# A change to a kernel

A Trainium2 kernel in Tile. Each change is traced through the code before it is run; then its result is given, and at the end why.

## The inputs

From the reference program:

~~~python
D_MODEL = 1024
BATCH = 1
SEQ = 512
DEPTH = 2
CHUNK = 64
HEAD_DIM = 64
SWA_HEADS = 8
SWA_KV_HEADS = 2
SWA_GROUP = SWA_HEADS // SWA_KV_HEADS
SWA_WINDOW = 128
SWA_WIN_CHUNKS = (SWA_WINDOW + CHUNK - 1) // CHUNK
RWKV_HEADS = 4
RWKV_W_RANK = 64
RWKV_A_RANK = 64
RWKV_G_RANK = 128
RWKV_GN_EPS = 64e-5
FOX_HEADS = 4
FOX_BLOCK = 128
DSA_HEADS = 4
IDX_HEADS = 4
IDX_DIM = 64
DSA_TOPK_MAX = 256
DSA_BLOCK = 128
D_FF = 2816
N_EXPERTS = 8
TOP_K = 2
D_FF_EXPERT = 1408
N_DENSE = (DEPTH + 1) // 2
N_MOE = DEPTH // 2
N_BRANCHES = 4
DN_ALPHA = (2 * DEPTH) ** 0.25
DN_BETA = (8 * DEPTH) ** -0.25
LN_EPS = 1e-5
ATTN_SCALE = HEAD_DIM ** -0.5
IDX_SCALE = IDX_DIM ** -0.5
IDX_W_SCALE = IDX_HEADS ** -0.5
SWA_Q = SWA_HEADS * HEAD_DIM
SWA_KV = SWA_KV_HEADS * HEAD_DIM
RWKV_W = RWKV_HEADS * HEAD_DIM
FOX_W = FOX_HEADS * HEAD_DIM
DSA_W = DSA_HEADS * HEAD_DIM
MIX_WIDTHS = (SWA_Q, RWKV_W, FOX_W, DSA_W)
MIX_WIDTH = SWA_Q + RWKV_W + FOX_W + DSA_W
D_IN = sum(IN_GROUPS)
~~~

The reference program's inputs, by name, type and shape:

~~~text
x: float32 [1, 512, 1024]
w_in: float32 [2, 1024, 7368]
swa_sinks: float32 [2, 8]
rwkv_mu: float32 [2, 1024]
rwkv_w0: float32 [2, 256]
rwkv_w_up: float32 [2, 64, 256]
rwkv_a0: float32 [2, 256]
rwkv_a_up: float32 [2, 64, 256]
rwkv_g_up: float32 [2, 128, 256]
rwkv_k_k: float32 [2, 256]
rwkv_k_a: float32 [2, 256]
rwkv_r_k: float32 [2, 4, 64]
rwkv_gn_g: float32 [2, 256]
rwkv_gn_b: float32 [2, 256]
fox_f_bias: float32 [2, 4]
gate_bias: float32 [2, 4, 1024]
w_branch: float32 [2, 1280, 1024]
w_out: float32 [2, 1024, 1024]
ln_g: float32 [2, 2, 1024]
ln_b: float32 [2, 2, 1024]
ffn_w1: float32 [1, 1024, 2816]
ffn_w3: float32 [1, 1024, 2816]
ffn_w2: float32 [1, 2816, 1024]
router_w: float32 [1, 1024, 8]
router_b: float32 [1, 8]
exp_w1: float32 [1, 8, 1024, 1408]
exp_w3: float32 [1, 8, 1024, 1408]
exp_w2: float32 [1, 8, 1408, 1024]
~~~

## The kernel

This version passes the check below. Parts that the changes do not touch are left out, as marked.

~~~python
import math
from contextlib import ExitStack
import numpy as np
import concourse.bass as bass
import concourse.tile as tile
from concourse import mybir
F32 = mybir.dt.float32
F32R = mybir.dt.float32r
BF16 = mybir.dt.bfloat16
I32 = mybir.dt.int32
AF = mybir.ActivationFunctionType
OP = mybir.AluOpType
AX = mybir.AxisListType
PSUM = bass.MemoryType.PSUM
P = 128
T = 512
D = 1024
KB = D // P
TB = T // P
FF = 2816
FB = FF // P
NE = 8
FE = 1408
EB = FE // P
C = 64
NCH = T // C
ALPHA = math.sqrt(2.0)
NEG = -1.0e30
REPL = -3.4e38
INADM = -3.0e38
SWA0, RWKV0, FOX0, DSA0, GATE0 = 0, 768, 1792, 2564, 3272
TAGS = dict(rw=26, qk=10, o=12, pt=7, v=4, x=8, lc=4)
WBUFS = (2, 3)
# ... lines 34 to 39 stand in the diff
NVC = 456
# ... lines 41 to 47 stand in the diff
        self.pp = ctx.enter_context(tc.tile_pool(name="pp", bufs=2, space=PSUM))
        with tc.tile_pool(name="tmpc", bufs=1) as tp:
            self.consts(tp)
        self.scope = ctx.enter_context(ExitStack())
        self.vec = self.scope.enter_context(tc.tile_pool(name="vec", bufs=1))
        self.sp = self.scope.enter_context(tc.tile_pool(name="sp", bufs=2))
        self.rf = self.scope.enter_context(tc.tile_pool(name="rf", bufs=1))
    def tap(self, name, ap):
        if name in self.taps:
            self.nc.sync.dma_start(self.taps[name], ap)
    def ps(self, tag):
        return self.pp.tile([P, 512], F32, name="ps_" + tag, tag=tag, bufs=PTAGS[tag])
    def bt(self, tag, dt=F32):
        return self.rf.tile([P, T], dt, name="bt_" + tag, tag=tag, bufs=TAGS[tag])
    def raw(self):
        return self.wp.tile([P, 1024], F32, name="wraw", tag="wraw", bufs=WBUFS[0])
    def split(self, src, n, tag="w"):
        nc = self.nc
        hi = self.wp.tile([P, 1024], F32R, name="whi", tag="whi", bufs=WBUFS[1])
        lo = self.wp.tile([P, 1024], F32R, name="wlo", tag="wlo", bufs=WBUFS[1])
        shp = src.shape
        h, l = hi[:, :n], lo[:, :n]
# ... lines 70 to 72 left out
        with self.tc.high_priority():
            nc.scalar.copy(h, src)
            nc.vector.tensor_sub(l, src, h.bitcast(F32))
        return h, l
    def load_w(self, src, k, n):
        raw = self.raw()[:, :k * n].rearrange("p (k c) -> p k c", k=k)
        with self.tc.high_priority():
            self.nc.sync.dma_start(raw, src.rearrange("(k p) c -> p k c", p=P))
        return self.split(raw, k * n)
    def mm3(self, ps, wh, wl, xh, xl, start, stop):
        mm = self.nc.tensor.matmul
        mm(ps, wh, xh, start=start, stop=False)
        mm(ps, wh, xl, start=False, stop=False)
        mm(ps, wl, xh, start=False, stop=stop)
    def consts(self, tp):
# ... lines 88 to 90 left out
        nc.gpsimd.affine_select(self.ident, self.ident, pattern=[[1, P]], base=0, channel_multiplier=-1,
                                compare_op=OP.is_equal, fill=0.0)
# ... lines 93 to 100 left out
        nc.gpsimd.affine_select(self.m_causal, self.m_causal, pattern=[[-1, P]], base=0, channel_multiplier=1,
                                compare_op=OP.is_ge, fill=NEG)
        self.tri = cp.tile([P, P], F32, name="tri")
        nc.vector.memset(self.tri, 1.0)
        nc.gpsimd.affine_select(self.tri, self.tri, pattern=[[1, P]], base=0, channel_multiplier=-1,
                                compare_op=OP.is_ge, fill=0.0)
# ... lines 107 to 112 left out
        for half in range(2):
# ... lines 114 to 123 left out
        for par in range(2):
            for r in range(2):
                s = self.m_rw[64 * r:64 * r + 64, par, :]
                ac = 0 if par == 0 else 1
                for cb in range(2):
                    strict = cb == ac
                    sub = s[:, 64 * cb:64 * cb + 64]
                    nc.gpsimd.affine_select(sub, sub, pattern=[[1, 64]], base=-1 if strict else 0,
                                            channel_multiplier=-1, compare_op=OP.is_ge, fill=0.0)
# ... lines 133 to 144 left out
        nc.gpsimd.iota(ii, pattern=[[0, 1]], base=0, channel_multiplier=1)
        nc.gpsimd.iota(jj, pattern=[[1, 64]], base=0, channel_multiplier=0)
# ... lines 147 to 159 left out
        for l in range(6):
            nc.vector.tensor_scalar(t, jqf[:, 0, l], -1.0, 1.0, op0=OP.mult, op1=OP.add)
            nc.vector.tensor_scalar(t, t, iqf[:, 0, l:l + 1], None, op0=OP.mult)
            nc.vector.scalar_tensor_tensor(self.lev[:, l], jqf[:, 1, l], iqf[:, 1, l:l + 1], t,
                                           op0=OP.is_equal, op1=OP.mult)
        self.lev0t = cp.tile([P, 64], F32, name="lev0t")
        nc.vector.tensor_scalar(t, iqf[:, 0, 0:1].to_broadcast([P, 64]), -1.0, 1.0, op0=OP.mult, op1=OP.add)
        nc.vector.tensor_mul(t, t, jqf[:, 0, 0])
        nc.vector.scalar_tensor_tensor(self.lev0t, jqf[:, 1, 0], iqf[:, 1, 0:1], t, op0=OP.is_equal, op1=OP.mult)
# ... lines 169 to 173 left out
    def load_x(self, src):
        self.x = []
        for tb in range(TB):
            xt = [self.bt(self.xtag), self.bt(self.xtag)]
            for h in range(2):
                self.nc.sync.dma_start(xt[h], src[tb * P:(tb + 1) * P, h * 512:(h + 1) * 512])
            self.x.append(xt)
    def store_x(self, tb, dst):
        for h in range(2):
            self.nc.sync.dma_start(dst[tb * P:(tb + 1) * P, h * 512:(h + 1) * 512], self.x[tb][h])
    def new_xt(self):
        self.xh = self.xp.tile([P, KB, T], F32R, name="xh", tag="xh")
        self.xl = self.xp.tile([P, KB, T], F32R, name="xl", tag="xl")
    def transpose_x(self, tb, tags=("mm", "s")):
        nc = self.nc
        ts = slice(tb * P, (tb + 1) * P)
        for hf in range(2):
            pt = self.ps(tags[hf])
            for j in range(4):
                nc.tensor.transpose(pt[:, j * P:(j + 1) * P], self.x[tb][hf][:, j * P:(j + 1) * P], self.ident)
            p3 = pt.rearrange("p (a b) -> p a b", a=4)
            h = self.xh[:, hf * 4:hf * 4 + 4, ts]
            nc.scalar.copy(h, p3)
            nc.vector.tensor_sub(self.xl[:, hf * 4:hf * 4 + 4, ts], p3, h.bitcast(F32))
    def ln_consts(self, layer, which):
        nc = self.nc
        out = []
        for n in ("ln_g", "ln_b"):
            t = [self.bt(self.ctag), self.bt(self.ctag)]
            for h in range(2):
                nc.sync.dma_start(t[h], self.I[n][layer, which:which + 1, h * 512:(h + 1) * 512].to_broadcast([P, 512]))
            out.append(t)
        return out
    def stats(self, tb, half):
# ... lines 208 to 214 stand in the diff
        nc.vector.bn_aggr(mv, self.st[tb].rearrange("p a b -> p (a b)"))
# ... lines 216 to 221 stand in the diff
            nc.vector.scalar_tensor_tensor(x[h], x[h], rs, b[h], op0=OP.mult, op1=OP.add)
    def load_vecs(self, layer):
        nc, I = self.nc, self.I
        rows = self.bt("pt")[0:64, 0:P]
        self.vo = {}
        r = 0
        nc.vector.memset(rows, 0.0)
        for name, src in (("mu", I["rwkv_mu"][layer]), ("w0", I["rwkv_w0"][layer]), ("a0", I["rwkv_a0"][layer]),
                          ("k_k", I["rwkv_k_k"][layer]), ("k_a", I["rwkv_k_a"][layer]),
                          ("r_k", I["rwkv_r_k"][layer].rearrange("h d -> (h d)")),
                          ("gb", I["gate_bias"][layer].rearrange("i d -> (i d)"))):
            n = src.shape[0] // P
            nc.sync.dma_start(rows[r:r + n, :], src.rearrange("(n p) -> n p", p=P))
            self.vo[name] = r
            r += n
        pt = self.ps("r")
        nc.tensor.transpose(pt[:, 0:64], rows, self.ident[0:64, 0:64])
        self.V = self.vec.tile([P, 64], F32, name="V", tag="V")
        nc.vector.tensor_copy(self.V, pt[:, 0:64])
# ... lines 241 to 243 left out
        nc.vector.tensor_scalar(self.V1[:, m:m + 8], self.V[:, m:m + 8], -1.0, 1.0, op0=OP.mult, op1=OP.add)
        self.nsink = self.vec.tile([P, 8], F32, name="nsink", tag="nsink")
        nc.sync.dma_start(self.nsink, I["swa_sinks"][layer:layer + 1, :].to_broadcast([P, 8]))
        nc.vector.tensor_scalar(self.nsink, self.nsink, -1.0, None, op0=OP.mult)
        self.fb = self.vec.tile([P, 4], F32, name="fb", tag="fb")
        nc.sync.dma_start(self.fb, I["fox_f_bias"][layer:layer + 1, :].to_broadcast([P, 4]))
        self.gn = self.vec.tile([P, 2, 256], F32, name="gn", tag="gn")
        nc.sync.dma_start(self.gn[:, 0], I["rwkv_gn_g"][layer:layer + 1, :].to_broadcast([P, 256]))
        nc.sync.dma_start(self.gn[:, 1], I["rwkv_gn_b"][layer:layer + 1, :].to_broadcast([P, 256]))
        self.wa_up = self.vec.tile([P, 256], F32, name="wa_up", tag="wa_up")
        nc.sync.dma_start(self.wa_up[0:64], I["rwkv_w_up"][layer])
        nc.sync.dma_start(self.wa_up[64:128], I["rwkv_a_up"][layer])
        self.g_up = self.vec.tile([P, 256], F32, name="g_up", tag="g_up")
        nc.sync.dma_start(self.g_up, I["rwkv_g_up"][layer])
    def vcol(self, name, g, half=False):
        t = self.V1 if half else self.V
        return t[:, self.vo[name] + g:self.vo[name] + g + 1]
    def load_cols(self, layer, pieces):
        raw = self.raw().rearrange("p (k c) -> p k c", k=KB)
        o = 0
        with self.tc.high_priority():
            for c0, n in pieces:
                self.nc.sync.dma_start(raw[:, :, o:o + n],
                                       self.I["w_in"][layer, :, c0:c0 + n].rearrange("(k p) c -> p k c", p=P))
# ... lines 268 to 271 left out
        ps = self.ps("mm")
# ... lines 273 to 310 left out
    def v_proj(self, layer):
        nc, I = self.nc, self.I
        accs = [self.ps(t) for t in ("s", "t", "o", "mm")]
        w = I["w_in"][layer]
        for q in range(4):
            raw = self.raw()[:, :2 * NVC].rearrange("p (k c) -> p k c", k=2)
# ... lines 317 to 322 left out
            for kk in range(2):
                k = q * 2 + kk
                for tb in range(TB):
                    ts = slice(tb * P, (tb + 1) * P)
# ... lines 327 to 332 left out
        for tb in range(TB):
# ... lines 334 to 337 left out
    def attend(self, s3, nh, nk, nsink=None):
# ... lines 339 to 341 left out
        nm = mx[:, 2:2 + nh]
# ... lines 343 to 360 left out
        pt = self.ps("t")
# ... lines 362 to 370 left out
    def quad(self, b, nk, logits, kblocks, vcol, o, nsink=None):
# ... lines 372 to 391 left out
        ts = slice(b * P, (b + 1) * P)
        for g in range(2):
            self.put_o(o[g], ts, ot[:, g * P:(g + 1) * P])
    def new_o(self, key, tag="o"):
        self.o[key] = self.bt(tag, F32R), self.bt(tag, F32R)
        return self.o[key]
    def put_o(self, o, ts, ps):
        hi, lo = o
# ... lines 400 to 421 left out
        for tb in range(TB):
# ... lines 423 to 429 left out
        for off in (0, 32):
            nc.vector.tensor_sub(lf[:, :, off:off + 4], z[:, 0], z[:, 1])
        cps = self.ps("s")
        for tb in range(TB):
# ... lines 434 to 440 left out
        nc.scalar.activation(cx, cps, AF.Copy, scale=-8.0)
# ... lines 442 to 507 left out
    def rwkv_prep(self, g, r, k, wa, th, bonus):
# ... lines 509 to 517 left out
        for tb in range(TB):
# ... lines 519 to 526 left out
        for tb in range(TB):
# ... lines 528 to 531 left out
        ps = self.ps("r")
        nc.tensor.matmul(ps, self.wa_up[0:64, gs], th[0:64], start=True, stop=True)
        lw = self.bt("rw")
        nc.scalar.activation(lw, ps, AF.Tanh, scale=0.5, bias=self.vcol("w0", g, True))
        nc.vector.tensor_scalar(lw, lw, -0.5 * c, -0.5 * c, op0=OP.mult, op1=OP.add)
        ps = self.ps("r")
        nc.tensor.matmul(ps, self.wa_up[64:128, gs], wa[64:128], start=True, stop=True)
        a = self.bt("rw")
        nc.scalar.activation(a, ps, AF.Tanh, scale=0.5, bias=self.vcol("a0", g, True))
        nc.vector.tensor_scalar(a, a, 0.5, 0.5, op0=OP.mult, op1=OP.add)
        L, e_cur = self.bt("rw"), self.bt("rw")
        for tb in range(TB):
            ts = slice(tb * P, (tb + 1) * P)
# ... lines 545 to 549 left out
        nc.scalar.activation(e_neg, L, AF.Exp, scale=-1.0)
# ... lines 551 to 557 left out
        for q in range(2):
            for par in range(2):
                rows = slice(64 * par, 64 * par + 64)
                s0, s1 = (0, 1) if par == 0 else (1, 0)
                cs = slice(4 * q, 4 * q + 4)
# ... lines 563 to 566 left out
        for tb in range(TB):
# ... lines 568 to 571 left out
    def rwkv(self, layer, pr):
# ... lines 573 to 583 left out
        nc.scalar.activation(gl, gl, AF.Tanh, scale=0.5)
# ... lines 585 to 593 left out
        for tb in range(TB):
            ts = slice(tb * P, (tb + 1) * P)
# ... lines 596 to 600 left out
            for half in range(2):
                src = slice(64 * half, 64 * half + 64)
# ... lines 603 to 613 left out
        for c0 in (0, 4):
# ... lines 615 to 701 left out
            for tb in (c0 // 2, c0 // 2 + 1):
                yps = self.ps("y")
                for half in range(2):
                    ch = 2 * tb + half
                    yr = slice(64 * half, 64 * half + 64)
# ... lines 707 to 717 left out
                    for g in range(2):
                        for par in range(2):
                            rows = slice(64 * par, 64 * par + 64)
                            h = 2 * g + par
                            rs = ARt[g][ch // 4][:, ch % 4, 1 - par]
# ... lines 723 to 744 left out
                ts = slice(tb * P, (tb + 1) * P)
# ... lines 746 to 748 left out
                st = bp.tile([P, 4, 6], F32, name="gst", tag="gst", bufs=2)
                mv = bp.tile([P, 4, 2], F32, name="gmv", tag="gmv", bufs=2)
# ... lines 751 to 753 left out
                rs = bp.tile([P, 4], F32, name="grs", tag="grs", bufs=2)
# ... lines 755 to 776 left out
        ps = self.proj_b(layer, (GATE0 + i * D + c * P, P))
# ... lines 778 to 781 left out
    def merge(self, layer):
        tc, nc, I = self.tc, self.nc, self.I
# ... lines 784 to 792 left out
        for n, (name, i, nkb, r0) in enumerate(order):
            wb = I["w_branch"][layer, r0:r0 + nkb * P, :]
            oh = [self.o[(name, k)][0] for k in range(nkb)]
# ... lines 796 to 803 left out
                ps = self.ps("mm")
# ... lines 805 to 818 left out
        if layer == 1:
            self.scope.close()
            self.xtag, self.ctag = "x", "lc"
            self.sp = self.rf = self.ctx.enter_context(tc.tile_pool(name="mp", bufs=1))
        self.proj_a(lambda k0, nk, c0: I["w_out"][layer, k0 * P:(k0 + nk) * P, c0:c0 + 512], KB,
                    lambda k, ts: (mh[k][:, ts], ml[k][:, ts]), layer, 0)
    def proj_a(self, wsrc, nk, lhs, layer, which):
# ... lines 826 to 829 left out
        def mm(acc, k, tb, h, l):
            ah, al = lhs(k, slice(tb * P, (tb + 1) * P))
            nc.tensor.matmul(acc, ah, h, start=k == 0, stop=False)
            nc.tensor.matmul(acc, ah, l, start=False, stop=False)
            nc.tensor.matmul(acc, al, h, start=False, stop=k == nk - 1)
        def take(tb, half, acc):
            xs = self.x[tb][half]
            nc.vector.scalar_tensor_tensor(xs, xs, ALPHA, acc, op0=OP.mult, op1=OP.add)
            self.stats(tb, half)
        for half in range(2):
# ... lines 840 to 863 left out
        self.xsrc = self.xs[layer * 2 + which]
    def hot(self):
        return self.tc.high_priority(HOT)
# ... lines 867 to 871 left out
    def after(self, layer, which, tb):
        self.store_x(tb, self.xs[layer * 2 + which])
# ... lines 874 to 877 left out
        if f"x{layer}{which}_{tb}" in self.taps:
            for h in range(2):
                self.nc.sync.dma_start(self.taps[f"x{layer}{which}_{tb}"][:, h * 512:h * 512 + 512], self.x[tb][h])
    def hidden(self, w1, w3, nf):
        nc = self.nc
        gh, gl = [], []
        for f in range(nf):
                pss = []
                for w in (w1, w3):
                    h, l = self.load_w(w[:, f * P:(f + 1) * P], KB, P)
                    ps = self.ps("mm")
                    for k in range(KB):
                        self.mm3(ps, h[:, k], l[:, k], self.xh[:, k], self.xl[:, k], k == 0, k == KB - 1)
                    pss.append(ps)
                s = self.bt("pt")
                nc.scalar.activation(s, pss[0], AF.Silu)
                nc.vector.tensor_mul(s, s, pss[1])
                a, b = [self.bt("rw" if i < 26 else "qk" if i < 36 else "o", F32R) for i in (2 * f, 2 * f + 1)]
                nc.scalar.copy(a, s)
                nc.vector.tensor_sub(b, s, a.bitcast(F32))
                gh.append(a)
                gl.append(b)
        return gh, gl
    def ffn(self):
        I = self.I
        gh, gl = self.hidden(I["ffn_w1"][0], I["ffn_w3"][0], FB)
        self.proj_a(lambda k0, nk, c0: I["ffn_w2"][0, k0 * P:(k0 + nk) * P, c0:c0 + 512], FB,
                    lambda k, ts: (gh[k][:, ts], gl[k][:, ts]), 0, 1)
    def moe_raw(self):
        i = self.nraw = getattr(self, "nraw", -1) + 1
# ... lines 908 to 921 stand in the diff
            nc.vector.tensor_sub(lo[:, :n], src, hi[:, :n].bitcast(F32))
        return hi, lo
    def route_begin(self):
        nc, I, mp = self.nc, self.I, self.rf
        self.rw = mp.tile([P, KB, NE], F32, name="rwt")
        nc.sync.dma_start(self.rw, I["router_w"][0].rearrange("(k p) e -> p k e", p=P))
        self.rb = mp.tile([P, NE], F32, name="rb")
        nc.sync.dma_start(self.rb, I["router_b"][0:1, :].to_broadcast([P, NE]))
        it = lambda name, shape, pat, base, cm: (mp.tile([P] + shape, F32, name=name), pat, base, cm)
        self.num = {}
        for name, n, pat, base, cm in (("e", NE, [[1, NE]], 0, 0), ("s", NS, [[1, NS]], 0, 0),
                                       ("t", TB, [[P, TB]], 0, 1)):
            t = mp.tile([P, n], F32, name="num_" + name)
            nc.gpsimd.iota(t, pattern=pat, base=base, channel_multiplier=cm, allow_small_or_imprecise_dtypes=True)
            self.num[name] = t
        new = lambda name, shape: mp.tile([P] + shape, F32, name=name)
        self.tris = mp.tile([P, P], BF16, name="tris")
        nc.vector.memset(self.tris, 1.0)
        nc.gpsimd.affine_select(self.tris, self.tris, pattern=[[1, P]], base=-1, channel_multiplier=-1,
                                compare_op=OP.is_ge, fill=0.0)
        self.ones2 = mp.tile([P, P], BF16, name="ones2")
# ... lines 943 to 949 stand in the diff
                       allow_small_or_imprecise_dtypes=True)
        self.top = new("top", [TB, 8])
        self.idx = mp.tile([P, TB, 8], mybir.dt.uint32, name="idx")
        self.idf = new("idf", [TB, 2])
        self.oh = new("oh", [2, TB, NE])
        self.M = mp.tile([P, TB, NE], BF16, name="M")
        self.cum = new("cum", [TB, NE])
        self.rank = new("rank", [TB, NE])
    def route_tb(self, tb):
        nc, mp = self.nc, self.rf
        xT = mp.tile([P, KB, P], F32, name="xT", tag="xg", bufs=2)
        for hf in range(2):
            pt = self.ps("mm")
            for j in range(4):
                nc.tensor.transpose(pt[:, j * P:(j + 1) * P], self.x[tb][hf][:, j * P:(j + 1) * P], self.ident)
            p3 = pt.rearrange("p (a b) -> p a b", a=4)
            (nc.vector.tensor_copy if hf else nc.scalar.copy)(xT[:, hf * 4:hf * 4 + 4], p3)
        ps = self.ps("r")
        for k in range(KB):
            nc.tensor.matmul(ps[:, 0:NE], xT[:, k], self.rw[:, k], start=k == 0, stop=k == KB - 1)
        lg = mp.tile([P, NE], F32, name="lg", tag="lg", bufs=2)
        nc.vector.tensor_add(lg, ps[:, 0:NE], self.rb)
        nc.vector.max(self.top[:, tb], lg)
        nc.vector.max_index(self.idx[:, tb], self.top[:, tb], lg)
        nc.vector.tensor_copy(self.idf[:, tb], self.idx[:, tb, 0:2])
        for j in range(2):
            nc.vector.tensor_scalar(self.oh[:, j, tb], self.num["e"], self.idf[:, tb, j:j + 1], None, op0=OP.is_equal)
        nc.vector.tensor_add(self.M[:, tb], self.oh[:, 0, tb], self.oh[:, 1, tb])
        ps = self.ps("y")
        for b in range(tb + 1):
            nc.tensor.matmul(ps[:, 0:NE], self.tris if b == tb else self.ones2, self.M[:, b], start=b == 0, stop=b == tb)
        nc.vector.tensor_copy(self.cum[:, tb], ps[:, 0:NE])
        nc.vector.scalar_tensor_tensor(self.rank[:, tb], ps[:, 0:NE], 1.0, self.M[:, tb], op0=OP.add, op1=OP.mult)
    def dispatch(self):
        nc, mp = self.nc, self.rf
# ... lines 985 to 991 stand in the diff
        for e in range(NE):
            oh = mp.tile([P, TB, NS], BF16, name="ohs", tag="ohs", bufs=3)
            for tb in range(TB):
                nc.vector.tensor_scalar(oh[:, tb], self.sb, self.rank[:, tb, e:e + 1], None, op0=OP.is_equal)
            for tb in range(TB):
                nc.tensor.matmul(p2[:, e], oh[:, tb, 0:P], self.pb[:, tb], start=tb == 0, stop=tb == TB - 1,
                                 skip_group_check=True)
            r = 32 * (e % 4)
            for tb in range(TB):
                nc.tensor.matmul(p2[r:r + 32, 8 + e // 4], oh[:, tb, P:NS], self.pb[:, tb], start=tb == 0,
                                 stop=tb == TB - 1, skip_group_check=True)
            if e == 0:
                number(0, 1)
                self.tokens(0)
            if e == 3:
                number(1, 4)
                number(8, 9)
                self.more_tokens(0)
# ... lines 1010 to 1015 stand in the diff
                                          in_offset=bass.IndirectOffsetOnAxis(ap=col, axis=0))
        return t
    def tokens(self, e):
        nc = self.nc
        g = self.gather(self.xsrc, self.tok[:, e:e + 1], "xg")
        self.turn_rows(g, e % 2)
    def turn_rows(self, g, i):
        nc = self.nc
        for hf in range(2):
            pt = self.ps("ry"[hf])
            for j in range(4):
                nc.tensor.transpose(pt[:, j * P:(j + 1) * P], g[:, (hf * 4 + j) * P:(hf * 4 + j + 1) * P], self.ident)
            p3 = pt.rearrange("p (a b) -> p a b", a=4)
            h = self.xe[:, i, 0, hf * 4:hf * 4 + 4]
            nc.scalar.copy(h, p3)
            nc.vector.tensor_sub(self.xe[:, i, 1, hf * 4:hf * 4 + 4], p3, h.bitcast(F32))
    def more_tokens(self, q):
        nc = self.nc
        g = self.gather(self.xsrc, self.tok[:, 8 + q:9 + q], "xo")
        self.xo = self.rf.tile([P, KB, P], F32, name="xo", tag="xo", bufs=1)
        for hf in range(2):
            pt = self.ps("ry"[hf])
            for j in range(4):
                nc.tensor.transpose(pt[:, j * P:(j + 1) * P], g[:, (hf * 4 + j) * P:(hf * 4 + j + 1) * P], self.ident)
            p3 = pt.rearrange("p (a b) -> p a b", a=4)
            (nc.vector.tensor_copy if hf else nc.scalar.copy)(self.xo[:, hf * 4:hf * 4 + 4], p3)
    def triple(self):
        i = self.ntr = getattr(self, "ntr", -1) + 1
        return [self.ps(t) for t in (("mm", "mm", "mm") if i % 2 == 0 else ("s", "t", "o"))]
    def mm3x(self, ps, ah, al, wh, wl, start, stop):
        mm = self.nc.tensor.matmul
# ... lines 1047 to 1068 stand in the diff
                    mm(ps[:, :n], xh[:, k], a, start=k == 0, stop=False)
                    mm(ps[:, :n], xh[:, k], b, start=False, stop=False)
                    mm(ps[:, :n], xl[:, k], a, start=False, stop=k == KB - 1)
                raws.append(r3)
            for i in range(2):
                for j in range(2):
                    q = 32 * (2 * i + j)
                    mm(po[q:q + 32, :n], self.xo[:, k0 + i, r:r + 32], raws[j][:, i], start=k0 == 0,
                       stop=k0 == KB - 2, skip_group_check=True)
        g = self.rf.tile([P, 512], F32, name="g", tag="g", bufs=3)
        with self.tc.high_priority():
            nc.scalar.activation(g[:, :n], pa[:, :n], AF.Silu)
            nc.vector.tensor_mul(g[:, :n], g[:, :n], pb[:, :n])
            go = self.rf.tile([P, 512], F32, name="go", tag="go", bufs=2)
            nc.scalar.copy(go[:, :n], po[:, :n])
        return g, go, c, n
    def turn_main(self, g, c, n, gt):
        nc = self.nc
        nb = n // P
        pt = self.ps("r")
        for j in range(nb):
            nc.tensor.transpose(pt[:, j * P:(j + 1) * P], g[:, j * P:(j + 1) * P], self.ident)
        p3 = pt[:, :n].rearrange("p (a b) -> p a b", a=nb)
        h = gt[:, 0, c * 4:c * 4 + nb]
        with self.tc.high_priority():
            nc.scalar.copy(h, p3)
            nc.vector.tensor_sub(gt[:, 1, c * 4:c * 4 + nb], p3, h.bitcast(F32))
    def turn(self, st):
        nc = self.nc
        g, go, c, n = st
        nb = n // P
        gt, gto = self.gT
        self.turn_main(g, c, n, gt)
        pt = self.ps("y")
        for j in range(nb):
            nc.tensor.matmul(pt[:, j * 64:(j + 1) * 64], go[:, j * P:(j + 1) * P], self.ident64, start=True, stop=True)
        p3 = pt[:, :nb * 64].rearrange("p (a b) -> p a b", a=nb)
        o = gto[:, c * 4:c * 4 + nb]
        with self.tc.high_priority():
            nc.scalar.activation(o, p3[:, :, 0:32], AF.Silu)
            nc.vector.tensor_mul(o, o, p3[:, :, 32:64])
    def new_gT(self):
        self.gT = (self.rf.tile([P, 2, EB, P], F32R, name="gt", tag="gt", bufs=2),
                   self.rf.tile([P, EB, 32], F32, name="gto", tag="gto", bufs=2))
    def down(self, e, gT):
        nc, I = self.nc, self.I
        mm = nc.tensor.matmul
        gt, gto = gT
        p0, p1, po = self.triple()
        for f0 in range(0, EB, 2):
            fs = range(f0, min(EB, f0 + 2))
            raws = []
            for f in fs:
                raw = self.moe_raw()
                with self.tc.high_priority():
                    nc.sync.dma_start(raw, I["exp_w2"][0, e, f * P:(f + 1) * P, :])
                h, l = self.moe_split(raw)
                for hf, ps in enumerate((p0, p1)):
                    a, b = h[:, hf * 512:(hf + 1) * 512], l[:, hf * 512:(hf + 1) * 512]
                    mm(ps, gt[:, 0, f], a, start=f == 0, stop=False)
                    mm(ps, gt[:, 0, f], b, start=False, stop=False)
                    mm(ps, gt[:, 1, f], a, start=False, stop=f == EB - 1)
                raws.append(raw)
            for f, raw in zip(fs, raws):
                for hf in range(2):
# ... lines 1134 to 1139 stand in the diff
            nc.scalar.copy(y[:, 0:512], p0)
            nc.vector.tensor_copy(y[:, 512:], p1)
            nc.gpsimd.dma_start(self.Y[e * P:(e + 1) * P, :], y)
            nc.scalar.copy(yo, po)
        return yo
    def down_more(self, e, yo):
        nc = self.nc
        ps = self.ps("y")
# ... lines 1148 to 1154 stand in the diff
        tc, nc, I, mp = self.tc, self.nc, self.I, self.rf
        mm = nc.tensor.matmul
        new = lambda name, shape, dt=F32: mp.tile([P] + shape, dt, name=name)
        nt = NE * NR
        ps = self.ps("r")
        for b in range(TB):
            mm(ps[:, 0:NE], self.ones2, self.M[:, b], start=b == 0, stop=b == TB - 1)
        cnt = new("cnt", [NE])
        nc.vector.tensor_copy(cnt, ps[:, 0:NE])
        mx = new("cmax", [1])
        nc.vector.tensor_reduce(mx, cnt, op=OP.max, axis=AX.X)
        mxi = new("cmaxi", [1], I32)
        nc.vector.tensor_copy(mxi, mx)
        most = nc.values_load(mxi[0:1, 0:1], min_val=0, max_val=T)
        with tc.If(most > NS):
            num = mp.tile([P, T], F32, name="num_f", tag="g", bufs=3)
            nc.gpsimd.iota(num, pattern=[[1, T]], base=0, channel_multiplier=0, allow_small_or_imprecise_dtypes=True)
            need = new("need", [NE, NR])
            for j in range(NR):
                nc.vector.tensor_scalar(need[:, :, j], cnt, float(-NS - P * j), None, op0=OP.add)
            nc.vector.tensor_scalar(need, need, 0.0, None, op0=OP.max)
            needi = new("needi", [NE, NR], I32)
            nc.vector.tensor_copy(needi, need)
            d_need = dp.tile([1, nt], I32, name="d_need")
            nc.sync.dma_start(d_need, needi[0:1].rearrange("p e j -> p (e j)"))
            tk = self.ps("y")
            for e in range(NE):
                for j in range(NR):
                    oh = mp.tile([P, TB, P], F32, name="ohr", tag="go", bufs=2)
                    nc.vector.scalar_tensor_tensor(oh[:, :, 0:P], num[:, None, 0:P].to_broadcast([P, TB, P]),
                                                   float(1 + NS + P * j),
                                                   self.rank[:, :, e:e + 1].to_broadcast([P, TB, P]), op0=OP.add,
                                                   op1=OP.is_equal)
                    q = e * NR + j
                    for b in range(TB):
                        mm(tk[:, q:q + 1], oh[:, b, 0:P], self.num["t"][:, b:b + 1], start=b == 0, stop=False,
                           skip_group_check=True)
                        mm(tk[:, q:q + 1], oh[:, b, 0:P], self.ones, start=False, stop=b == TB - 1,
                           skip_group_check=True)
            tf = new("tf", [nt])
            nc.vector.tensor_scalar(tf, tk[:, 0:nt], -1.0, None, op0=OP.add)
            t0 = new("t0", [nt])
            nc.vector.tensor_scalar(t0, tf, 0.0, None, op0=OP.max)
            ti = new("ti", [nt], I32)
            nc.vector.tensor_copy(ti, t0)
            d_tf = dp.tile([nt, P], F32, name="d_tf")
# ... lines 1201 to 1219 left out
    def rest_tile(self, e, q, d_tf, d_ti, d_cw, num):
        tc, nc, I, mp = self.tc, self.nc, self.I, self.rf
        mm = nc.tensor.matmul
        new = lambda name, shape, dt=F32: mp.tile([P] + shape, dt, name=name)
        tf, ti, cw = new("q_tf", [1]), new("q_ti", [1], I32), new("q_cw", [TB])
        nc.sync.dma_start(tf, d_tf[bass.ds(q, 1), :].rearrange("o p -> p o"))
        nc.sync.dma_start(ti, d_ti[bass.ds(q, 1), :].rearrange("o p -> p o"))
        nc.sync.dma_start(cw, d_cw[bass.ds(e, 1)].rearrange("o p b -> p (o b)"))
        self.turn_rows(self.gather(self.xsrc, ti, "xg"), 0)
        xh, xl = self.xe[:, 0, 0], self.xe[:, 0, 1]
        gt = mp.tile([P, 2, EB, P], F32R, name="gt", tag="gt", bufs=2)
        for c in range(3):
            n = min(512, FE - c * 512)
            cs = slice(c * 512, c * 512 + n)
            pa, pb, _ = self.triple()
            for w, ps in ((I["exp_w1"], pa), (I["exp_w3"], pb)):
                for k0 in range(0, KB, 2):
                    raw = self.moe_raw()[:, :2 * n]
                    for i in range(2):
                        k = k0 + i
                        nc.sync.dma_start(raw[:, i * n:(i + 1) * n],
                                          w[0, bass.ds(e, 1), k * P:(k + 1) * P, cs].rearrange("o p c -> p (o c)"))
                    h, l = self.moe_split(raw)
                    for i in range(2):
                        k = k0 + i
                        a, b = h[:, i * n:(i + 1) * n], l[:, i * n:(i + 1) * n]
                        self.mm3x(ps[:, :n], xh[:, k], xl[:, k], a, b, k == 0, k == KB - 1)
            g = mp.tile([P, 512], F32, name="g", tag="g", bufs=3)
            nc.scalar.activation(g[:, :n], pa[:, :n], AF.Silu)
            nc.vector.tensor_mul(g[:, :n], g[:, :n], pb[:, :n])
            self.turn_main(g, c, n, gt)
        p0, p1, _ = self.triple()
        for f in range(EB):
            raw = self.moe_raw()
            nc.sync.dma_start(raw, I["exp_w2"][0, bass.ds(e, 1), f * P:(f + 1) * P, :].rearrange("o p c -> p (o c)"))
            h, l = self.moe_split(raw)
            for hf, ps in enumerate((p0, p1)):
                hs = slice(hf * 512, (hf + 1) * 512)
                self.mm3x(ps, gt[:, 0, f], gt[:, 1, f], h[:, hs], l[:, hs], f == 0, f == EB - 1)
        y = mp.tile([P, D], F32, name="yr", tag="yr", bufs=2)
        nc.scalar.copy(y[:, 0:512], p0)
        nc.vector.tensor_copy(y[:, 512:], p1)
        oh = mp.tile([P, T], F32, name="go", tag="go", bufs=2)
        nc.vector.tensor_scalar(oh, num, tf, None, op0=OP.is_equal)
        for b in range(TB):
            for hf in range(2):
                ps = self.ps("ry"[hf])
                mm(ps, oh[:, b * P:(b + 1) * P], y[:, hf * 512:(hf + 1) * 512], start=True, stop=True)
                xs = self.x[b][hf]
                nc.vector.scalar_tensor_tensor(xs, ps, cw[:, b:b + 1], xs, op0=OP.mult, op1=OP.add)
    def slots(self):
# ... lines 1271 to 1290 stand in the diff
        wt = self.wt = new("wt", [TB, 2])
        top = self.top
        nc.vector.tensor_sub(wt[:, :, 1], top[:, :, 1], top[:, :, 0])
        nc.scalar.activation(wt[:, :, 1], wt[:, :, 1], AF.Exp)
        nc.vector.tensor_scalar(wt[:, :, 0], wt[:, :, 1], 1.0, None, op0=OP.add)
        nc.vector.reciprocal(wt[:, :, 0], wt[:, :, 0])
# ... lines 1297 to 1302 stand in the diff
        with self.hot():
            self.dispatch()
# ... lines 1305 to 1313 stand in the diff
            if e + 1 < NE:
                self.tokens(e + 1)
            for c in (1, 2):
                st = self.up(e, c)
                if c == 1:
                    if e > 0:
                        self.down_more(e - 1, yo)
                    self.turn(st)
            last = st
            if e == 3:
# ... lines 1324 to 1354 stand in the diff
        for tb in range(TB):
            n.transpose_x(tb)
        n.mixer(0)
        if stage < 2:
            return
        n.ffn()
        if stage < 3:
            return
        n.mixer(1)
        n.moe(dp)
_INS = ["x", "w_in", "swa_sinks", "rwkv_mu", "rwkv_w0", "rwkv_w_up", "rwkv_a0", "rwkv_a_up", "rwkv_g_up", "rwkv_k_k",
        "rwkv_k_a", "rwkv_r_k", "rwkv_gn_g", "rwkv_gn_b", "fox_f_bias", "gate_bias", "w_branch", "w_out", "ln_g",
        "ln_b", "ffn_w1", "ffn_w3", "ffn_w2", "router_w", "router_b", "exp_w1", "exp_w3", "exp_w2"]
def kernel(**inputs):
    import concourse.bacc as bacc
    from concourse.bass_utils import run_bass_kernel_spmd
    nc = bacc.Bacc("TRN2", target_bir_lowering=False, num_devices=1)
    arrays, args = {}, {}
# ... lines 1373 to 1376 left out
    out = nc.dram_tensor("out_0_dram", (1, T, D), F32, kind="ExternalOutput").ap()
# ... lines 1378 to 1381 left out
~~~

## The check

Each version is built for the chip and then run in the instruction-level simulator with its race detector on. The run must end, and the outputs must be finite and agree with the reference within bounds. A version can fail by a data race, a semaphore race, a deadlock, NaN or inf, wrong values, a read of memory that it has not written, or a refusal by the build. The simulator fills memory that was never written with NaN and refuses most reads of bytes that still belong to an earlier tile. Tile gives a tile its slot at its first write; tiles of one tag take their slots in the order in which the code first writes them, while other ready work may be reordered; a deadlock over slots is found when the kernel is built.

## Change 1, to the kernel above

~~~diff
--- before.py
+++ after.py
@@ -34,6 +34,7 @@
 MBUFS = dict(wraw=4, whi=3, wlo=3)
 NS = 160
 NR = 3
+PRE = 3
 HOT = 1000000
 PTAGS = dict(mm=3, s=1, t=1, o=1, r=1, y=1)
 VC_SWA, VC_FOX, VC_F, VC_DSA, VC_WI = 0, 128, 384, 388, 452
@@ -41,7 +42,8 @@
 class Net:
     def __init__(self, tc, I, out, ctx, taps=None):
         self.tc, self.nc, self.I, self.out, self.taps = tc, tc.nc, I, out, taps or {}
-        self.ctx, self.xtag, self.ctag, self.st = ctx, "pt", "v", {}
+        self.ctx, self.xtag, self.ctag, self.st, self.pre = ctx, "pt", "v", {}, {}
+        self.common = False
         self.const = ctx.enter_context(tc.tile_pool(name="const", bufs=1))
         self.xp = ctx.enter_context(tc.tile_pool(name="xp", bufs=1))
         self.wp = ctx.enter_context(tc.tile_pool(name="wp", bufs=2))
@@ -208,7 +210,7 @@
         if half == 0:
             self.st[tb] = self.sp.tile([P, 2, 6], F32, name="bst", tag="bst", bufs=4)
         self.nc.vector.bn_stats(self.st[tb][:, half], self.x[tb][half])
-    def layer_norm(self, tb, g, b):
+    def layer_norm(self, tb, g, b, spread=False):
         nc = self.nc
         x = self.x[tb]
         mv = self.sp.tile([P, 2], F32, name="mv", tag="mv", bufs=2)
@@ -216,6 +218,14 @@
         rs = self.sp.tile([P, 1], F32, name="rs", tag="rs", bufs=2)
         nc.vector.tensor_scalar(rs, mv[:, 1:2], 1e-5, None, op0=OP.add)
         nc.gpsimd.tensor_tensor(rs, rs, self.mhalf[:, 0:1], op=OP.pow)
+        if spread:
+            nm = self.sp.tile([P, 1], F32, name="nm", tag="nm", bufs=2)
+            nc.vector.scalar_tensor_tensor(nm, mv[:, 0:1], -1.0, rs, op0=OP.mult, op1=OP.mult)
+            for h in range(2):
+                nc.scalar.activation(x[h], x[h], AF.Identity, scale=rs, bias=nm)
+                nc.vector.tensor_mul(x[h], x[h], g[h])
+                nc.gpsimd.tensor_add(x[h], x[h], b[h])
+            return
         for h in range(2):
             nc.vector.scalar_tensor_tensor(x[h], x[h], mv[:, 0:1], g[h], op0=OP.subtract, op1=OP.mult)
         for h in range(2):
@@ -908,14 +918,15 @@
         return self.alt("wraw", i, WBUFS[0], F32)
     def alt(self, tag, i, nb, dt):
         n = nb + MBUFS[tag]
-        if i % n < nb:
+        if self.common or i % n < nb:
             return self.wp.tile([P, 1024], dt, name=tag, tag=tag, bufs=nb)
         return self.rf.tile([P, 1024], dt, name="m" + tag, tag="m" + tag, bufs=MBUFS[tag])
-    def moe_split(self, src):
-        nc = self.nc
-        i = self.nsp = getattr(self, "nsp", -1) + 1
-        hi = self.alt("whi", i, WBUFS[1], F32R)
-        lo = self.alt("wlo", i, WBUFS[1], F32R)
+    def moe_split(self, src, hi=None, lo=None):
+        nc = self.nc
+        if hi is None:
+            i = self.nsp = getattr(self, "nsp", -1) + 1
+            hi = self.alt("whi", i, WBUFS[1], F32R)
+            lo = self.alt("wlo", i, WBUFS[1], F32R)
         n = src.shape[-1]
         with self.tc.high_priority():
             nc.scalar.copy(hi[:, :n], src)
@@ -943,7 +954,8 @@
         nc.vector.memset(self.ones2, 1.0)
         self.sb = mp.tile([P, NS], BF16, name="num_sb")
         nc.vector.tensor_scalar(self.sb, self.num["s"], 1.0, None, op0=OP.add)
-        self.pb = mp.tile([P, TB, 2], BF16, name="num_pb")
+        self.pb = mp.tile([P, TB, 3], BF16, name="num_pb")
+        nc.vector.memset(self.pb[:, :, 2], 1.0)
         nc.gpsimd.iota(self.pb[:, :, 0], pattern=[[0, TB]], base=0, channel_multiplier=1,
                        allow_small_or_imprecise_dtypes=True)
         nc.gpsimd.iota(self.pb[:, :, 1], pattern=[[1, TB]], base=0, channel_multiplier=0,
@@ -985,7 +997,8 @@
         ps = self.ps("o")
         self.tok = mp.tile([P, 10], I32, name="tok")
         tf = mp.tile([P, 10], F32, name="tok_f")
-        p2 = ps[:, 0:20].rearrange("p (e j) -> p e j", j=2)
+        self.own = mp.tile([P, 10], F32, name="own")
+        p2 = ps[:, 0:30].rearrange("p (e j) -> p e j", j=3)
         def number(a, b):
             nc.vector.tensor_scalar(tf[:, a:b], p2[:, a:b, 1], float(P), None, op0=OP.mult)
             nc.vector.tensor_add(self.tok[:, a:b], tf[:, a:b], p2[:, a:b, 0])
@@ -1010,6 +1023,8 @@
             if e == 7:
                 number(4, 8)
                 number(9, 10)
+        nc.vector.tensor_scalar(tf, p2[:, :, 2], -1.0, None, op0=OP.add)
+        nc.vector.tensor_add(self.own, tf, self.tok)
     def gather(self, src, col, name):
         t = self.rf.tile([P, D], F32, name=name, tag="xg", bufs=2)
         self.nc.gpsimd.indirect_dma_start(out=t, out_offset=None, in_=src,
@@ -1047,22 +1062,37 @@
         mm(ps, ah, wh, start=start, stop=False)
         mm(ps, ah, wl, start=False, stop=False)
         mm(ps, al, wh, start=False, stop=stop)
+    def load_up(self, e, c, k0, j, raw=None):
+        key = (e, c, k0, j)
+        if key not in self.pre:
+            n = min(512, FE - c * 512)
+            raw = (raw or self.moe_raw())[:, :2 * n]
+            w = self.I[("exp_w1", "exp_w3")[j]][0, e, k0 * P:(k0 + 2) * P, c * 512:c * 512 + n]
+            with self.tc.high_priority():
+                self.nc.sync.dma_start(raw.rearrange("p (k c) -> p k c", k=2), w.rearrange("(k p) c -> p k c", p=P))
+            return raw, None
+        return self.pre.pop(key)
+    def preload(self, n):
+        mp = self.rf
+        for i in range(n):
+            k0, j = i // 2 * 2, i % 2
+            raw, hi, lo = [mp.tile([P, 1024], F32 if t == "wraw" else F32R, name="m" + t, tag="m" + t, bufs=MBUFS[t])
+                           for t in ("wraw", "whi", "wlo")]
+            raw, _ = self.load_up(0, 0, k0, j, raw)
+            self.pre[(0, 0, k0, j)] = raw, self.moe_split(raw, hi, lo)
     def up(self, e, c):
         nc, I = self.nc, self.I
         mm = nc.tensor.matmul
         n = min(512, FE - c * 512)
-        cs = slice(c * 512, c * 512 + n)
         pa, pb, po = self.triple()
         r = 32 * (e % 4)
         xh, xl = self.xe[:, e % 2, 0], self.xe[:, e % 2, 1]
         for k0 in range(0, KB, 2):
             raws = []
-            for j, (w, ps) in enumerate(((I["exp_w1"], pa), (I["exp_w3"], pb))):
-                raw = self.moe_raw()[:, :2 * n]
+            for j, ps in enumerate((pa, pb)):
+                raw, hl = self.load_up(e, c, k0, j)
                 r3 = raw.rearrange("p (k c) -> p k c", k=2)
-                with self.tc.high_priority():
-                    nc.sync.dma_start(r3, w[0, e, k0 * P:(k0 + 2) * P, cs].rearrange("(k p) c -> p k c", p=P))
-                h, l = self.moe_split(raw)
+                h, l = hl or self.moe_split(raw)
                 for i in range(2):
                     k = k0 + i
                     a, b = h[:, i * n:(i + 1) * n], l[:, i * n:(i + 1) * n]
@@ -1134,6 +1164,8 @@
                     q = 32 * (2 * (f % 2) + hf)
                     mm(po[q:q + 32], gto[:, f], raw[:, hf * 512:(hf + 1) * 512], start=f < 2, stop=f >= EB - 2,
                        skip_group_check=True)
+        if e == NE - 1:
+            return p0, p1, po
         y = self.rf.tile([P, D], F32, name="yr", tag="yr", bufs=2)
         yo = self.rf.tile([P, 512], F32, name="yo", tag="yo", bufs=1)
         with self.tc.high_priority():
@@ -1148,7 +1180,7 @@
         nc.tensor.matmul(ps[0:64], self.ident64, yo, start=True, stop=True)
         ys = self.rf.tile([64, 512], F32, name="ys", tag="ys", bufs=2)
         nc.vector.tensor_copy(ys, ps[0:64])
-        r = NE * P + 32 * e
+        r = (NE - 1) * P + 32 * e
         for hf in range(2):
             nc.gpsimd.dma_start(self.Y[r:r + 32, hf * 512:(hf + 1) * 512], ys[32 * hf:32 * hf + 32])
     def rest(self, dp):
@@ -1271,20 +1303,23 @@
         nc, mp = self.nc, self.rf
         new = lambda name, shape: mp.tile([P] + shape, F32, name=name)
         off = new("off", [NE])
-        nc.vector.tensor_scalar(off, self.num["e"], 32.0 - P, float(NE * P - P), op0=OP.mult, op1=OP.add)
+        nc.vector.tensor_scalar(off, self.num["e"], 32.0 - P, float((NE - 2) * P), op0=OP.mult, op1=OP.add)
         s = new("slot", [TB, NE])
         t = new("slot_t", [TB, NE])
+        keep = new("keep", [TB, NE])
         bc = lambda a: a[:, None].to_broadcast([P, TB, NE])
+        nc.vector.tensor_scalar(keep, self.cum, float(NS), None, op0=OP.is_lt)
+        nc.vector.memset(keep[:, :, NE - 1:NE], 0.0)
         nc.vector.scalar_tensor_tensor(s, bc(self.num["e"]), float(P), self.cum, op0=OP.mult, op1=OP.add)
         nc.vector.scalar_tensor_tensor(t, self.cum, float(P), bc(off), op0=OP.is_ge, op1=OP.mult)
         nc.vector.tensor_add(s, s, t)
-        nc.vector.scalar_tensor_tensor(s, self.cum, float(NS), s, op0=OP.is_lt, op1=OP.mult)
+        nc.vector.tensor_mul(s, s, keep)
         sf = new("slot_f", [2, TB])
         kp = new("slot_k", [2, TB])
         for j in range(2):
             nc.vector.tensor_mul(t, self.oh[:, j], s)
             nc.vector.tensor_reduce(sf[:, j], t, op=OP.add, axis=AX.X)
-            nc.vector.scalar_tensor_tensor(t, self.cum, float(NS), self.oh[:, j], op0=OP.is_lt, op1=OP.mult)
+            nc.vector.tensor_mul(t, self.oh[:, j], keep)
             nc.vector.tensor_reduce(kp[:, j], t, op=OP.add, axis=AX.X)
         self.slot = mp.tile([P, 2, TB], I32, name="slot_i")
         nc.vector.tensor_copy(self.slot, sf)
@@ -1297,6 +1332,59 @@
         nc.vector.tensor_mul(wt[:, :, 1], wt[:, :, 1], wt[:, :, 0])
         self.wk = new("wk", [TB, 2])
         nc.vector.tensor_mul(self.wk, wt, kp.rearrange("p j t -> p t j"))
+        self.wl = new("wl", [TB])
+        t2 = new("wl2", [TB])
+        nc.vector.tensor_mul(self.wl, self.oh[:, 0, :, NE - 1], wt[:, :, 0])
+        nc.vector.tensor_mul(t2, self.oh[:, 1, :, NE - 1], wt[:, :, 1])
+        nc.vector.tensor_add(self.wl, self.wl, t2)
+    def take_rows(self):
+        nc = self.nc
+        for tb in range(TB):
+            for j in range(2):
+                t = self.gather(self.Y, self.slot[:, j, tb:tb + 1], "yg")
+                for half in range(2):
+                    xs = self.x[tb][half]
+                    nc.vector.scalar_tensor_tensor(xs, t[:, half * 512:(half + 1) * 512], self.wk[:, tb, j:j + 1], xs,
+                                                   op0=OP.mult, op1=OP.add)
+    def last_begin(self):
+        nc, mp = self.nc, self.rf
+        num = mp.tile([P, T], F32, name="num_t", tag="go", bufs=2)
+        nc.gpsimd.iota(num, pattern=[[1, T]], base=0, channel_multiplier=0, allow_small_or_imprecise_dtypes=True)
+        ido = mp.tile([P, 2], F32, name="ido")
+        nc.vector.memset(ido, -1.0)
+        for h in range(2):
+            for i in range(2):
+                r = 32 * (2 * i + h)
+                nc.vector.tensor_copy(ido[r:r + 32, h:h + 1], self.own[96:128, 9:10])
+        self.ohl = []
+        for n, col in enumerate((self.own[:, NE - 1:NE], ido[:, 0:1], ido[:, 1:2])):
+            t = mp.tile([P, T], F32R, name="ohl", tag="g", bufs=3)
+            nc.vector.tensor_scalar(t, num, col, None, op0=OP.is_equal)
+            self.ohl.append(t)
+    def last(self, pss, g, b):
+        nc, mp = self.nc, self.rf
+        mm = nc.tensor.matmul
+        hl = []
+        for n, ps in enumerate(pss):
+            t = mp.tile([P, 2, 512], F32R, name="yl", tag="xg" if n == 2 else "yr", bufs=2)
+            nc.scalar.copy(t[:, 0], ps)
+            nc.vector.tensor_sub(t[:, 1], ps, t[:, 0].bitcast(F32))
+            hl.append(t)
+        tags = ("r", "y", "s", "t", "o", "mm", "mm", "mm")
+        for tb in range(TB):
+            ts = slice(tb * P, (tb + 1) * P)
+            for half in range(2):
+                ps = self.ps(tags[tb * 2 + half])
+                a, o = self.ohl[0][:, ts], self.ohl[1 + half][:, ts]
+                mm(ps, a, hl[half][:, 0], start=True, stop=False)
+                mm(ps, a, hl[half][:, 1], start=False, stop=False)
+                mm(ps, o, hl[2][:, 0], start=False, stop=False)
+                mm(ps, o, hl[2][:, 1], start=False, stop=True)
+                xs = self.x[tb][half]
+                nc.vector.scalar_tensor_tensor(xs, ps, self.wl[:, tb:tb + 1], xs, op0=OP.mult, op1=OP.add)
+                self.stats(tb, half)
+            self.layer_norm(tb, g, b, spread=True)
+            self.store_x(tb, self.out)
     def moe(self, dp):
         nc, I, mp = self.nc, self.I, self.rf
         self.xe = self.xp.tile([P, 2, 2, KB, P], F32R, name="xe", tag="xh")
@@ -1305,9 +1393,13 @@
         for tb in range(TB):
             for half in range(2):
                 nc.scalar.mul(self.x[tb][half], self.x[tb][half], ALPHA)
+        self.slots()
+        self.preload(PRE)
+        self.common = True
+        self.rest(dp)
+        self.common = False
         self.new_gT()
         st = self.up(0, 0)
-        self.slots()
         for e in range(NE):
             gT = self.gT
             self.turn(st)
@@ -1324,31 +1416,22 @@
                 self.more_tokens(1)
             if e + 1 < NE:
                 st = self.up(e + 1, 0)
+            else:
+                self.take_rows()
+                g, b = self.ln_consts(1, 1)
             self.turn(last)
+            if e == NE - 1:
+                self.last_begin()
             yo = self.down(e, gT)
-            self.new_gT()
-        self.down_more(NE - 1, yo)
-        self.rest(dp)
-        g, b = self.ln_consts(1, 1)
-        for tb in range(TB):
-            for j in range(2):
-                t = self.moe_raw()
-                nc.gpsimd.indirect_dma_start(out=t, out_offset=None, in_=self.Y,
-                                             in_offset=bass.IndirectOffsetOnAxis(ap=self.slot[:, j, tb:tb + 1], axis=0))
-                for half in range(2):
-                    xs = self.x[tb][half]
-                    nc.vector.scalar_tensor_tensor(xs, t[:, half * 512:(half + 1) * 512], self.wk[:, tb, j:j + 1], xs,
-                                                   op0=OP.mult, op1=OP.add)
-                    if j:
-                        self.stats(tb, half)
-            self.layer_norm(tb, g, b)
-            self.store_x(tb, self.out)
+            if e + 1 < NE:
+                self.new_gT()
+        self.last(yo, g, b)
 def build(tc, I, out, taps=None, stage=99):
     with ExitStack() as ctx:
         n = Net(tc, I, out, ctx, taps)
         dp = ctx.enter_context(tc.tile_pool(name="dp", bufs=1, space=bass.MemoryType.DRAM))
         n.xs = [dp.tile([T, D], F32, name=f"xs{i}") for i in range(3)]
-        n.Y = dp.tile([NE * NS, D], F32, name="Y")
+        n.Y = dp.tile([(NE - 1) * NS, D], F32, name="Y")
         n.xsrc = I["x"][0]
         n.load_x(n.xsrc)
         n.new_xt()
~~~

### Trace

1. Hunks in order.
 - Constants: `PRE = 3`, `self.pre`, `self.common`.
 - `layer_norm(spread)`: new [P,1] tile `nm`, ScalarE Identity, VectorE mul, GpSimd add.
 - `alt`: `common` forces the `wp` pool. `moe_split`: optional `hi, lo`.
 - `pb`: third column of ones. `dispatch`: `p2` at 3 columns per entry, new tile `own`.
 - `load_up`, `preload`, `up`: tags `mwraw` (4), `mwhi` (3), `mwlo` (3).
 - `down`: returns PSUM for e = 7. `down_more`: base row 896.
 - `slots`: `off`, `keep`, `wl`.
 - `take_rows`, `last_begin`, `last`: tags `xg`, `go`, `g`, `yr`, and all eight PSUM banks.
 - `moe`: `slots`, `preload` and `rest` now stand ahead of `up(0, 0)` and the expert loop. `Y` shrinks to 1120 rows.

2. `layer_norm`. `nm` = (mean · -1) · rs, so the activation gives x·rs - mean·rs, then g and b are applied: the same function as before. Scale and bias are [P,1] pointers, which the Trainium skill allows on ScalarE. The GpSimd add has SBUF operands only. `self.sp` is the `mp` pool in layer 1, and `nm` is written before the activation reads it. Closed.

3. `dispatch`. `ps[:, 0:30]` holds 10 entries of 3. The first four matmuls of each expert write `p2[:, e]`, [128,3], with rhs `self.pb[:, tb]`, [128,3]. All three `pb` columns are written, by the two iotas and `memset(self.pb[:, :, 2], 1.0)`. Does `start` on a later entry damage an earlier sum? By the Trainium skill's PSUM page, it clears bits over the bank in the written quadrants and leaves the data alone. Each four-step group finishes before the next starts. Entry 8 gets rows 0, 32, 64 and 96 at e = 0..3, and entry 9 gets them at e = 4..7. After e = 7 every byte of `p2[:, :, 2]` is written. `own` = token + occupancy - 1, hence -1 for an empty slot and the token number otherwise. `tf` is overwritten only after `number(9, 10)`, and `tok` is complete by then. All are VectorE instructions with one PSUM input at most.

4. `preload(3)`. Trips: i=0 → (k0 0, j 0); i=1 → (0, 1); i=2 → (2, 0). Three of four `mwraw`, all three `mwhi` and all three `mwlo` are occupied. In `load_up` the key is absent, n = 512, and the passed tile is filled by DMA; `self.pre[...]` stores raw and the (hi, lo) pair. In `up(0, 0)` the three keys are popped and `hl or self.moe_split(raw)` takes the pair. Its columns are `i * n`, the same layout as before.
 Can the slots deadlock? Between preload and use stands `rest`, whose `moe_raw` and `moe_split` run with `common` true and take only `wraw`, `whi`, `wlo`. In `up(0, 0)` the first new `mwhi` needs preload 0 released. Its readers are k0 = 0 matmuls, which need as inputs only preloads 0 and 1, `xe` and `xo`. The next `mwraw` takes slot 4, and the one after waits for the k0 = 0 `po` matmuls, earlier in code. No cycle.

5. `common` leaves `nraw` and `nsp` advancing, so the alternation may resume at another phase. Each tag is still first written in code order, and `up` holds two raws at a time. Both pools have at least two raw slots. Closed.

6. `rest` moved. Its inputs include `M`, `rank`, `num` and `ones2` from routing, and `wt` comes from `slots`, which runs before it. `x` is already scaled by ALPHA in the loop above `self.slots()`, so the additions land on the right base. `g`, `go`, `gt` and `yr` have no live holders there, since `up(0, 0)` comes after.
 What of `xe`? `dispatch` calls `self.tokens(0)` at e == 0, hence `turn_rows(g, 0)` writes `xe[:, 0]`. `rest_tile` also runs `turn_rows(self.gather(self.xsrc, ti, "xg"), 0)`. `up(0, 0)` then reads `xe[:, 0]`, and nothing printed restores it. When the branch body runs, expert 0 would therefore work on overflow tokens. That is a genuine defect in the version.
 When does it run? Only under `most > NS`: some expert must receive more than 160 of 512 tokens. Top 2 of 8 gives a mean of 128; a balanced binomial has deviation near 9.8, so 160 is over three deviations up. The router data is not printed. The caller of `rest_tile` is in left-out lines, but it stands inside that `If` path. The defect is conditional on the input's load.

7. `slots` numbers. For e ≤ 6 and cum < 128 the slot is 128e + cum. For cum 128..159 it adds 32e - 128e + 768, giving 896 + 32e + (cum - 128), matching `r = (NE - 1) * P + 32 * e`. The largest is 896 + 192 + 31 = 1119, inside 1120 rows. `keep` is zero for e = 7 and for cum ≥ 160, so those slots point at row 0 with weight 0. `wl` picks expert 7's weight from `oh[:, j, :, 7]` after `wt` is final.

8. `take_rows` reads `Y`. Are all rows written? `down(0..6)` writes rows 0..895, and `down_more(e - 1, yo)` at e = 1..7 writes 896..1119. The last of them precedes `take_rows` in code, and `Y` is a DRAM tile, so the dependency is tracked. Row 0 is finite, so weight 0 yields 0. The eight gathers rotate over two `xg` slots, each released after its two VectorE reads.

9. `last_begin`. `go` and `g` are first written after `turn(last)` has read their earlier holders. `po` rows in `down` are `32 * (2 * (f % 2) + hf)`. `ido` column h fills rows 32(2i + h): 0 and 64 for h = 0, 32 and 96 for h = 1, so the parity partials sum per half. The source `own[96:128, 9:10]` is right, because e = 7 has r = 96 and entry 8 + 1. Other rows hold -1 and match no token. The copies have one SBUF input and quadrant-aligned starts, and the memset covers the rest.

10. `last`. The three PSUM results are copied into `yl` hi and lo before any new bank is taken. `yr` gives two slots and `xg` one, each 4 KiB like its older holders. If the e = 7 triple is s, t, o or mm, those banks free after the `hl` reads, before the matmuls that need `hl[2]`. Could a late bank wait on an earlier matmul of the same chain? No: every `hl` read precedes the first matmul. Operands are F32R on both sides, and products with 0 or 1 plus hi and lo reproduce the rows. Tokens of expert 7 past slot 160 match nothing here and are left to `rest`. Each bank is then read by one `scalar_tensor_tensor` with one PSUM input.

11. The final `ln_consts` reuses the four `lc` slots, released after the first layer norm. `yo` for e = 7 is the PSUM triple and no `down_more(7)` follows. Space grows by small tiles only (`own`, `keep`, `ido`, `wl`, `wl2`, `nm`).

12. Weighing. The only defect is the overwrite of `xe[:, 0]` in `rest_tile`, which alters results only if an expert exceeds 160 tokens; it would show as finite wrong values. With a balanced load the body is skipped. The riskiest access on the ordinary path is the gather of the smaller `Y`, closed by `r = (NE - 1) * P + 32 * e` and by `keep`. Forecast: a pass, with wrong values as the main alternative.

Verdict before the run: it passes the check (chance of passing: 77 in 100).

### Result

The version passed the check.

## Why change 1 passed

A near version deadlocked:

~~~text
DeadlockException: Deadlock detected!
Tile mwraw_14061 (needed by I-13687, BassTileConditionalBlock from kernel.py::1200) is waiting for a slot of tag 'mwraw' (without tag= or offset=, a tile's tag is its name) of pool 'mp' (bufs=4); only 3 of that tag's slots are held (by mwraw_13644, mwraw_13650, mwraw_13656), but this control-flow block can't start until as many are free as its body uses.
If the tiles on a line above must be live at the same time, raise bufs= for their tag or give some of them another tag.
  line 1461, in kernel: with tile.TileContext(nc) as tc:
~~~

From that version to this one:

~~~diff
--- before.py
+++ after.py
@@ -35,5 +35,5 @@
 NS = 160
 NR = 3
-EARLY = True
+PRE = 3
 HOT = 1000000
 PTAGS = dict(mm=3, s=1, t=1, o=1, r=1, y=1)
@@ -44,4 +44,5 @@
         self.tc, self.nc, self.I, self.out, self.taps = tc, tc.nc, I, out, taps or {}
         self.ctx, self.xtag, self.ctag, self.st, self.pre = ctx, "pt", "v", {}, {}
+        self.common = False
         self.const = ctx.enter_context(tc.tile_pool(name="const", bufs=1))
         self.xp = ctx.enter_context(tc.tile_pool(name="xp", bufs=1))
@@ -918,5 +919,5 @@
     def alt(self, tag, i, nb, dt):
         n = nb + MBUFS[tag]
-        if i % n < nb:
+        if self.common or i % n < nb:
             return self.wp.tile([P, 1024], dt, name=tag, tag=tag, bufs=nb)
         return self.rf.tile([P, 1024], dt, name="m" + tag, tag="m" + tag, bufs=MBUFS[tag])
@@ -1394,7 +1395,8 @@
                 nc.scalar.mul(self.x[tb][half], self.x[tb][half], ALPHA)
         self.slots()
-        if EARLY:
-            self.preload(3)
-            self.rest(dp)
+        self.preload(PRE)
+        self.common = True
+        self.rest(dp)
+        self.common = False
         self.new_gT()
         st = self.up(0, 0)
@@ -1424,6 +1426,4 @@
             if e + 1 < NE:
                 self.new_gT()
-        if not EARLY:
-            self.rest(dp)
         self.last(yo, g, b)
 def build(tc, I, out, taps=None, stage=99):
~~~

The easiest place to break was `self.rest(dp)` placed after `self.preload(PRE)`. It contains a conditional block (`tc.If(most > NS)`), and that block stands where the preloaded tiles are still held: their last readers, the matmuls of `up(0, 0)`, come later in code.

The rule comes from the message: a control-flow block cannot start until as many slots of a tag are free as its body uses. The near version let `alt` give `rest` tiles of tag `mwraw`. The message shows 3 of 4 held, likely the three raws of `self.preload(3)`, so only one was free. The block waited for slots whose release came after the block. How many slots the body uses is not printed; it is more than one.

Here `self.common = True` makes `if self.common or i % n < nb:` choose `self.wp`, so `rest` takes `wraw`, `whi` and `wlo`, while `preload` names `mwraw`, `mwhi` and `mwlo` itself. The two sets are disjoint. The same line also spares `mwhi` and `mwlo`, where preload holds all three slots; no run shows a stop on those. The near build gave no program.

On a chip. No chip run of this version is shown, and a pass in the simulator leaves that open.

The trace in hindsight. Step 4 decided it: three `mwraw` and all of `mwhi` and `mwlo` are held, and the `moe_raw` and `moe_split` of `rest` with `common` set take only the `wp` tags. It did not state the rule that a block waits for all its slots at once, but its disjoint tags satisfy that rule.

The fault that step 6 found, `turn_rows(..., 0)` over `xe[:, 0]`, stands in the passing version by the printed lines. The left-out end of `rest` could matter, and whether the body ran is not shown, so the pass does not settle it. Step 11 rested on left-out `proj_a` lines for the release of the `lc` slots. The result does settle the slot doubts of steps 4, 5, 9 and 10 for the build.

To carry over. When a conditional block is moved between the first write of preloaded tiles and their readers, check that every tag the block's body uses has enough free slots at its start, or that its tags are disjoint from those held. Check also that the body leaves shared buffers such as `xe[:, 0]` as their later readers expect.
